# A change to a kernel

A Trainium2 kernel in raw Bass. Each change is traced through the code before it is run; then its result is given, and at the end why.

## The inputs

From the reference program:

~~~python
D_MODEL = 1024
BATCH = 1
SEQ = 256
DEPTH = 2
D_MIX = D_MODEL
GLA_HEADS = 4
GLA_DK = 64
GLA_DV = 128
GLA_QK = GLA_HEADS * GLA_DK
GLA_WIDTH = GLA_HEADS * GLA_DV
GLA_LOWRANK = 16
GLA_TAU = 16.0
GLA_CHUNK = 64
SSD_HEADS = 8
SSD_HEADDIM = 64
SSD_WIDTH = SSD_HEADS * SSD_HEADDIM
SSD_GROUPS = 2
SSD_STATE = 64
SSD_BC = SSD_GROUPS * SSD_STATE
SSD_CONV = 4
SSD_CONV_DIM = SSD_WIDTH + 2 * SSD_BC
SSD_CHUNK = 128
D_FF = 3584
N_EXPERTS = 8
TOP_K = 2
EPS = 1e-6
IN_SIZES = (GLA_QK, GLA_QK, GLA_WIDTH, GLA_WIDTH, GLA_LOWRANK,
            SSD_WIDTH, SSD_WIDTH, SSD_BC, SSD_BC, SSD_HEADS)
IN_SPLITS = [int(s) for s in np.cumsum(IN_SIZES)[:-1]]
D_IN_PROJ = int(sum(IN_SIZES))
DEPTH_2 = 1
GRID_W = 64
CTX_LEN = 256
N_MOD = 6
D_HY = 512
HY_ORDER = 2
HY_BANDS = 16
HY_EMB = 1 + 2 * HY_BANDS
HY_FFN = 64
HY_DECAY_TARGET = 1e-2
HY_FAST_PCT = 0.3
HY_SLOW_PCT = 1.5
NA_HEADS = 8
HEAD_DIM = 64
D_NA = NA_HEADS * HEAD_DIM
WIN_ROWS = 8
WIN_COLS = 16
ROPE_THETA = 10000.0
def setup_inputs(seed=0):
    out = dict(first_inputs(seed))
    for name, value in second_inputs(seed + 1).items():
        if name != "x":
            out[name + "_2"] = value
    return out
def setup_inputs(seed=0):
    import zlib
    import numpy as np
    out = dict(_drawn_inputs(seed))
    spreads = {}
    factors = {'gla_norm_w': 3.875,
     'conv_b': 3.036,
     'ssd_norm_w': 3.441,
     'norm1_g_2': 3.35,
     'b_in_2': 2.815,
     'hy_conv_b_2': 3.485,
     'hy_f1_b_2': 4.127,
     'hy_f2_b_2': 3.364,
     'hy_f3_b_2': 3.024,
     'hy_sin_freq_2': 6.095,
     'q_norm_g_2': 8.0,
     'k_norm_g_2': 22.097,
     'na_rpb_2': 64.0,
     'norm2_g_2': 8.0,
     'peer_u_2': 2.783}
    for name, (base, spread) in spreads.items():
        noise = np.random.default_rng([zlib.crc32(name.encode()), seed]).standard_normal(out[name].shape)
        drawn = base * np.exp(spread * noise) if base else spread * noise
        out[name] = jnp.asarray(drawn.astype(out[name].dtype))
    for name, factor in factors.items():
        out[name] = (out[name] * factor).astype(out[name].dtype)
    return out
~~~

## The kernel

This version passes the check below. Parts that the changes do not touch are left out, as marked.

~~~python
import math
from collections import deque
from contextlib import ExitStack
from itertools import chain
import numpy as np
import concourse.bass as bass
from concourse import mybir
ALU = mybir.AluOpType
ACT = mybir.ActivationFunctionType
AX = mybir.AxisListType
F32 = mybir.dt.float32
U32 = mybir.dt.uint32
# ... lines 13 to 15 left out
D = 1024
L = 256
EPS = 1e-6
# ... lines 19 to 25 stand in the diff
    at, out = 0, {}
    for name, n in items:
# ... lines 28 to 43 left out
class Views:
    pass
# ... lines 46 to 54 left out
class Count:
    def __init__(self, sems):
        self.sems, self.at, self.counting = sems, {}, True
        self.restart()
    def restart(self):
        self.n = dict.fromkeys(self.sems, 0)
        self.stage(next(iter(self.sems)))
    def stage(self, name):
        self.name, self.sem = name, self.sems[name]
    def mark(self, inst, name=None):
        inst.then_inc(self.sem, 1)
        self.n[self.name] += 1
        if name is not None:
            self.at[name] = self.now
        return inst
    @property
    def now(self):
        return (self.sem, self.n[self.name])
    def __getitem__(self, name):
        return self.at.get(name, (self.sem, 1)) if self.counting else self.at[name]
class Psum:
    def __init__(self, banks):
        self.banks, self.emptied = banks, {}
        self.restart()
    def restart(self):
        self.n, self.held, self.bank, self.before = {}, {}, {}, {}
    def place(self, name, among=range(8)):
        n = self.n.get(among, 0)
        i, self.n[among] = among[n % len(among)], n + 1
        self.before[name], self.held[i], self.bank[name] = self.held.get(i), name, self.banks[i]
        return self.banks[i]
# ... lines 86 to 106 stand in the diff
ASIDE = (2, 3, 6, 7)
NOWN = 7
def row_places():
    turn, had, out = deque(range(NOWN + 4)), {}, []
# ... lines 111 to 120 left out
def program(nc, T):
    with ExitStack() as ctx:
        def sb(name, n, dt=F32):
            return ctx.enter_context(nc.sbuf_tensor(name, [128, n], dt))[:, :]
        def sem(name):
            return ctx.enter_context(nc.semaphore(name))
        P = Count({s: sem(f"pe_{s}") for s in STAGES})
        V = Count({s: sem(f"dve_{s}") for s in STAGES})
        A = Count({s: sem(f"act_{s}") for s in STAGES})
        G = Count({s: sem(f"pool_{s}") for s in STAGES})
# ... lines 131 to 133 left out
        xT = sb("xT", 2048).rearrange("p (k t) -> p k t", k=8)
        mods = sb("mods", 4 * 48)
        small = sb("small", 32)
        accb = sb("accb", 1024)
        selb = sb("sel", 1024)
        with ExitStack() as stage:
            hflat = stage.enter_context(nc.sbuf_tensor("h", [128, 2048], F32))[:, :]
            slots = [stage.enter_context(nc.sbuf_tensor(f"ring{i}", [128, SLOT], F32))[:, :] for i in range(NSLOT)]
            arena = stage.enter_context(nc.sbuf_tensor("arena", [128, ARENA], F32))[:, :]
        hflat_r = sb("h_r", 2048, F32R)
        slots_r = [sb(f"ring_r{i}", SLOT, F32R) for i in range(NSLOT)]
# ... lines 145 to 154 stand in the diff
                                                      ("pv", "x", "cs", "wide", "sel", "ms")]
        row_sems = [sem(f"rows{i}_gathered") for i in range(NROWS)]
        in_c, in_c2, in_c2_again = [(sem(f"{n}_loaded"), 16 * k) for n, k in (("c", 1), ("c2", 2), ("c2_again", 1))]
        in_ctx, in_hc = (sem("ctx_loaded"), 16), (sem("hc_loaded"), 16)
        out_stored = (sem("out_stored"), 16)
        def pvc(name, i=0, n=1, rows=128):
            o = PV[name][0] + i
            return pv[0:rows, o:o + n]
# ... lines 163 to 170 left out
        def v4(x, k):
            return x.rearrange("p (k t) -> p k t", k=k)
        class Arena:
            def __init__(self, limit=ARENA):
                self.at, self.limit = 0, limit
            def __call__(self, n):
                a, self.at = self.at, self.at + n
                assert self.at <= self.limit, (self.at, self.limit)
                return arena[:, a:a + n]
        ident, ones, bones = cst("ident"), cst("ones"), cst("bones")
        m2 = mods[:, 96:192].rearrange("p (c m) -> p c m", c=2)
        mod = [mods[:, 0:48], mods[:, 48:96], m2[:, 0, :], m2[:, 1, :]]
        scr_end = arena[:, ARENA - 3336:ARENA - 1024]
# ... lines 184 to 202 stand in the diff
            xbc = buf(6 * 259)
            m.xbc = xbc.rearrange("p (k t) -> p k t", k=6)
# ... lines 205 to 227 left out
            m.rr1 = hflat[:, 512:768]
            m.yT = v4(xbc[:, 0:1024], 4)
# ... lines 230 to 245 stand in the diff
                return arena_r[:, o:o + n], arena_r[:, o + n:o + 2 * n]
            m.htm = v4(buf(2048), 2)
            xg = [(hflat_r[:, 0:1024], hflat_r[:, 1024:2048]), both(1024)]
# ... lines 249 to 315 left out
        def row_buffer(i):
# ... lines 317 to 321 left out
            used = P["pq", 2 * n + 1] if n < 4 else P["pscore", 7]
            return slots[s][:, 2048 * h:2048 * h + 2048], P["rows", had] if had is not None else used
        mx, fm, mo, se2, pr = mixer_memory(), ffn_memory(), moe_memory(), second_memory(), peer_memory()
        def moe_units(turn):
            for i in range(57):
                if i < 56:
                    for w in ("mg", "mu"):
                        for h in range(2):
                            yield w, turn, i, h
# ... lines 331 to 337 stand in the diff
        def rows_of(name, n=4, cols=D):
            return v4(ring.buf[name][:, 0:n * cols], n)
        def acc(m):
            return ps.banks[m // 2][:, 256 * (m % 2):256 * (m % 2) + 256]
        def half(b, j):
            return b[:, 256 * j:256 * j + 256]
# ... lines 344 to 352 stand in the diff
            for n in range(4):
                load_ada(ada0[n])
            for l in range(2):
                hidden = list(behind[f"mix{l}"])
# ... lines 357 to 364 left out
                load(("w_in", l, "g"), T[f"w_g{l}"])
                for t in hidden:
                    load_ada(t)
# ... lines 368 to 405 stand in the diff
            e.dma_start(hc, T["hc"]).then_inc(in_hc[0], 16)
# ... lines 407 to 415 left out
            hidden = list(behind["second"])
            for n in range(8, 10):
                load(("w_in2", 512 * n), T["w_in2"][n])
                load_ada(hidden.pop(0))
            for t in hidden:
                load_ada(t)
# ... lines 422 to 428 stand in the diff
            for n in range(4):
                load(("w_pq", n), T["w_pq"][n])
            load("keys", T["keysT"])
            e.wait_ge(*V["out"])
            e.dma_start(T["out"].rearrange("(k p) t -> p k t", p=128), xT).then_inc(out_stored[0], 16)
            e.wait_ge(*out_stored)
        def pe(e):
            def bank(name, among=range(8)):
                b = ps.place(name, among)
                if ps.free(name):
                    e.wait_ge(*ps.free(name))
                return b
            def summed(out, pairs):
                for i, (a, b) in enumerate(pairs):
                    last = e.matmul(out, a, b, start=(i == 0), stop=(i == len(pairs) - 1))
                return last
            def turned(b, ins):
                at = 0
                for x in ins:
                    k, m = x.shape
# ... lines 449 to 454 stand in the diff
                ring.emptied[name] = P.now
# ... lines 456 to 462 left out
            def norm(name, n=8):
                b = bank(name)
                e.wait_ge(*A[name, "squares"])
                P.mark(summed(b[:, 0:256], [(ones, sq_of[name][:, k, :]) for k in range(n)]), name)
# ... lines 467 to 472 left out
            def mixer(l):
# ... lines 474 to 478 left out
                e.wait_ge(*A["hT", "norm1", l])
# ... lines 480 to 621 left out
            def dense_ffn():
# ... lines 623 to 651 stand in the diff
            def route():
# ... lines 653 to 655 left out
                e.wait_ge(*A["hT", "norm2", 1])
# ... lines 657 to 668 left out
                summed(b[:, 8:16], [(ones, m.m8[:, 0:8]), (cst("tri"), m.m8[:, 8:16])])
# ... lines 670 to 679 stand in the diff
                    for q in range(2):
# ... lines 681 to 686 left out
                    b = bank(("pw", turn, x), WORK)
# ... lines 688 to 694 stand in the diff
                    for h in range(2):
                        high, low = (v4(p, 4) for p in split((w, turn, i, h)))
                        for k in range(4):
# ... lines 698 to 704 stand in the diff
                        for n in range(2):
                            bank(("my", turn, x, n), (3 + n,))
                    e.wait_ge(*V["act low", turn, i])
                    for h in range(2):
                        high, low = (v4(p, 2) for p in split(("md", turn, i, h)))
                        for j in range(2):
                            acts = m.ath[:, 2 * h + j, :], m.atl[:, 2 * h + j, :]
                            for n in range(2):
                                c = slice(512 * n, 512 * n + 512)
# ... lines 714 to 720 stand in the diff
                    for p in pairs:
# ... lines 722 to 727 left out
                for i in range(56):
                    x, f = divmod(i, 7)
                    if f == 0:
                        e.wait_ge(*V["xg low", turn, x])
# ... lines 732 to 762 left out
            with e.Else():
                e.sem_inc(P.sem, P.n["moe2"])
# ... lines 765 to 772 left out
            def piece(c0, i, n, rhs, ready):
                def f():
# ... lines 775 to 778 left out
                    e.wait_ge(*A[ready])
# ... lines 780 to 786 left out
            def piece_tm(i, rhs, ready):
                def f():
# ... lines 789 to 792 left out
                    e.wait_ge(*A[ready])
# ... lines 794 to 805 left out
            for i, (wname, rows) in enumerate((("f1w", 33), ("f2w", 64), ("f3w", 64))):
# ... lines 807 to 809 left out
                src = hcc("feats", rows=33) if i == 0 else m.ha[0:64, :]
# ... lines 811 to 921 left out
            def query(h, quarters=range(4)):
                tile = cols_of(("w_pq", h // 2))
                for i in quarters:
                    if i == 0:
                        arrived(("w_pq", h // 2))
                        e.wait_ge(*A["hT peer"])
# ... lines 928 to 958 left out
            for t in range(2):
                for q in range(2):
                    bank(("peer", t, q), (2 * t + q,))
                for n in range(32):
# ... lines 963 to 969 left out
                    for j in range(4):
                        rows = row_buffer(4 * g + j)[0]
                        for c in range(8):
                            last = e.matmul(ps.banks[2 * t + c // 4][:, 128 * (c % 4):128 * (c % 4) + 128],
                                            rows[:, 1024 + 128 * c:1152 + 128 * c], m.diag[g % 2][:, j, :],
                                            start=(n == 0 and j == 0 and c % 4 == 0), stop=(n == 31 and j == 3),
                                            skip_group_check=True)
# ... lines 977 to 979 left out
        def dve(e):
            def v(inst, name=None):
                V.mark(inst, name)
                e.wait_ge(*V.now)
# ... lines 984 to 988 left out
            def rstd(name, src, scale, out):
                v(e.tensor_scalar(out, src, scale, EPS, ALU.mult, ALU.add))
                emptied(name)
# ... lines 992 to 999 stand in the diff
                else:
                    v(e.scalar_tensor_tensor(gs, sc, 1.0, g, ALU.add, ALU.mult))
# ... lines 1002 to 1020 stand in the diff
            V.stage("ada")
            e.wait_ge(*in_pv)
            some(ada(ada0[0]), 4)
# ... lines 1024 to 1026 left out
            def mixer(l):
                m = mx
                V.stage(f"mix{l}")
                hidden = chain.from_iterable(ada(t) for t in behind[f"mix{l}"])
# ... lines 1031 to 1059 left out
                e.wait_ge(*G["zero", l])
# ... lines 1061 to 1133 left out
                for n in range(3):
# ... lines 1135 to 1137 left out
                    for h in range(4):
                        r = slice(64 * (h % 2), 64 * (h % 2) + 64)
                        at = 256 * (h // 2) + 128 * (h % 2)
                        src = b[r, at:at + 128]
# ... lines 1142 to 1157 left out
                e.wait_ge(*G["zero2", l])
# ... lines 1159 to 1183 left out
                for i in range(4):
                    e.wait_ge(*P["mix", l, 2 * i + 1])
                    for mm in (2 * i, 2 * i + 1):
                        residual(acc(mm), mod[l][:, 16:24], mm)
                    emptied(("mix", l, i))
                V.at["x", "mix", l] = V.now
# ... lines 1190 to 1204 stand in the diff
                for i in range(4):
                    emptied(("ff", i))
                V.at["x", "ffn"] = V.now
# ... lines 1208 to 1238 left out
            def experts(turn):
# ... lines 1240 to 1258 left out
                    emptied(("pw", turn, x))
# ... lines 1260 to 1266 stand in the diff
                    v(e.tensor_tensor(m.atl, v4(ps.bank["mt", turn, i], 4), m.ath.bitcast(F32), ALU.subtract),
                      ("act low", turn, i))
# ... lines 1269 to 1279 left out
                for i in range(56):
# ... lines 1281 to 1294 left out
                    e.wait_ge(*P["mu", turn, i, 1])
                    e.wait_ge(*A["msil", turn, i])
                    v(e.tensor_tensor(m.acts[i % 2], m.acts[i % 2], ps.bank["mu", turn, i], ALU.mult), ("mact", turn, i))
# ... lines 1298 to 1305 left out
            for l in range(2):
# ... lines 1307 to 1313 stand in the diff
            experts(0)
            V.at["moe done"] = V.now
# ... lines 1316 to 1320 left out
            with e.Else():
                e.sem_inc(V.sem, V.n["moe2"])
# ... lines 1323 to 1359 left out
            e.wait_ge(*G["zh"])
# ... lines 1361 to 1404 left out
            e.wait_ge(*G["kp zero"])
# ... lines 1406 to 1427 left out
            e.wait_ge(*ring.loaded["bias"])
# ... lines 1429 to 1431 left out
            hidden = chain.from_iterable(ada(t) for t in behind["second"])
# ... lines 1433 to 1490 left out
            def gates(t, h):
                gate = m.gate[t][:, 16 * h:16 * h + 16]
# ... lines 1493 to 1533 left out
        def act(e):
            def a(out, src, func, name=None, **kw):
                A.mark(e.activation(out, src, func, **kw), name)
                e.wait_ge(*A.now)
# ... lines 1538 to 1542 left out
            def root(name, out):
                e.wait_ge(*V["rstd", name])
# ... lines 1545 to 1555 stand in the diff
            A.stage("ada")
# ... lines 1557 to 1559 left out
            def mixer(l):
# ... lines 1561 to 1614 left out
                a(m.ysq, m.yT, ACT.Square, ("ysq", l))
# ... lines 1616 to 1632 stand in the diff
                e.wait_ge(*in_c2_again)
                a(accb, accb, ACT.Silu, "silu c2 again")
# ... lines 1635 to 1641 left out
            def experts(turn):
                m = mo
                def gathered(x):
                    for q in range(2):
                        b = taken(("xg", turn, x, q))
                        if q == 0 and x > 1:
                            e.wait_ge(*P["mu", turn, 7 * (x - 2) + 6, 1])
                        a(m.xgh[x % 2][:, 4 * q:4 * q + 4, :], v4(b, 4), ACT.Copy, ("xg", turn, x, q))
# ... lines 1650 to 1659 stand in the diff
                        e.wait_ge(*P["md", turn, i - 1, 1])
                    a(m.ath, v4(b, 4), ACT.Copy, ("act high", turn, i))
                def down(x):
                    e.wait_ge(*P["md", turn, 7 * x + 6, 1])
# ... lines 1664 to 1672 left out
                for i in range(56):
# ... lines 1674 to 1682 left out
                    e.wait_ge(*P["mg", turn, i, 1])
# ... lines 1684 to 1697 left out
            for l in range(2):
# ... lines 1699 to 1702 left out
                    e.wait_ge(*V["x", "ffn"])
# ... lines 1704 to 1715 stand in the diff
            experts(0)
            A.at["moe done"] = A.now
# ... lines 1718 to 1722 left out
            with e.Else():
                e.sem_inc(A.sem, A.n["moe2"])
# ... lines 1725 to 1729 left out
            e.wait_ge(*V["first done"])
# ... lines 1731 to 1778 left out
            e.wait_ge(*G["kcp zero"])
# ... lines 1780 to 1813 left out
            e.wait_ge(*V["x", "second"])
# ... lines 1815 to 1825 left out
            def exp_gates(t, h):
                gate = m.gate[t][:, 16 * h:16 * h + 16]
# ... lines 1828 to 1852 left out
        def pool(e):
            def g(inst, name=None):
                G.mark(inst, name)
                e.wait_ge(*G.now)
            m = mx
            for l in range(2):
                G.stage(f"mix{l}")
                e.wait_ge(*A["hT", "norm1", l])
# ... lines 1861 to 1866 left out
            e.wait_ge(*V["first done"])
# ... lines 1868 to 1875 left out
            for i in range(256):
# ... lines 1877 to 1879 left out
                base, freed = row_buffer(i)
# ... lines 1881 to 1891 stand in the diff
        block = ctx.enter_context(nc.Block())
# ... lines 1893 to 1944 left out
def kernel(**x):
# ... lines 1946 to 1991 left out
    bias = x["na_rpb_2"][0][:, dr, dcx].reshape(8, 2, 128, 256).transpose(2, 1, 0, 3).reshape(128, 4096)
    def cols(w, n=512):
        k, m = w.shape
        return w.reshape(k // 128, 128, m // n, n).transpose(2, 1, 0, 3).reshape(m // n, 128, k // 128 * n)
# ... lines 1996 to 1998 left out
        return w.reshape(-1, 4, 128, 1024).transpose(0, 2, 1, 3).reshape(-1, 128, 4096)
# ... lines 2000 to 2006 stand in the diff
        "moe_w_down": downs(x["moe_w_down"][0].reshape(-1, 1024)),
        "w_ada": turned(x["w_ada_2"][0]), "w_in2": cols(x["w_in_2"][0]), "f4w": x["hy_f4_w_2"][0],
# ... lines 2009 to 2018 left out
        for name, at in (("qk", 0), ("v", 512), ("g", 1024), ("z", 1552), ("xs", 2064)):
# ... lines 2020 to 2022 left out
    ins, T = {}, {}
# ... lines 2024 to 2026 left out
        T[name] = nc.dram_tensor(f"in_{name}", a.shape, mybir.dt.from_np(a.dtype), kind="ExternalInput").ap()
# ... lines 2028 to 2031 left out
~~~

## The check

Each version is built for the chip and then run in the instruction-level simulator with its race detector on. The run must end, and the outputs must be finite and agree with the reference within bounds. A version can fail by a data race, a semaphore race, a deadlock, NaN or inf, wrong values, a read of memory that it has not written, or a refusal by the build. The simulator fills memory that was never written with NaN and refuses most reads of bytes that still belong to an earlier tile. The race detector takes semaphore waits and drains, with what follows from them, as order. Queue order serves between TensorE's matmuls and transposes, except in the row-tile case below; on another engine it does not order a compute instruction's write after an earlier compute instruction's read, whatever the distance. It also counts as data races, when nothing orders them, two engines on one PSUM bank and 32-partition quadrant, reads included; two matmuls from different row tiles of one tiling mode into one bank and quadrant; and two Pool instructions in which different Q7 cores both read or both write the same 16 partitions, the cores being counted from each operand's start partition. A wait on an engine's compute instruction covers its earlier compute instructions. Most reads of SBUF or PSUM bytes last written under another tensor's name are refused, padding included.

## Change 1, to the kernel above

~~~diff
--- before.py
+++ after.py
@@ -19,7 +19,6 @@
 SLOT = 4096
 NSLOT = 5
 ARENA = 22848
-NPART = 10
 NHIGH = 6
 BIG = -3.0e38
 def layout(items):
@@ -86,21 +85,33 @@
     def free(self, name):
         return self.emptied.get(self.before[name])
 class Ring:
-    def __init__(self, bufs, sems):
-        self.bufs, self.sems, self.emptied, self.loaded, self.buf, self.slot = bufs, sems, {}, {}, {}, {}
+    def __init__(self, bufs, halves, sems):
+        self.bufs, self.halves, self.sems = bufs, halves, sems
+        self.emptied, self.loaded, self.buf, self.slot, self.half = {}, {}, {}, {}, {}
         self.restart()
     def restart(self):
         self.n, self.order, self.held, self.before = 0, list(range(len(self.bufs))), {}, {}
-        self.bytes = [0] * len(self.bufs)
+        self.bytes = [0] * len(self.halves)
+    def take(self, name, s, halves):
+        self.bytes[halves[0]] += 16
+        self.before[name] = list(dict.fromkeys(self.held[h] for h in halves if h in self.held))
+        for h in halves:
+            self.held[h] = name
+        self.loaded[name] = (self.sems[halves[0]], self.bytes[halves[0]])
+        return self.sems[halves[0]]
     def place(self, name):
-        s = self.order[self.n % len(self.order)]
+        s = self.order[self.n // 2 % len(self.order)]
+        self.n += 2
+        self.buf[name], self.slot[name] = self.bufs[s], s
+        return self.bufs[s], self.take(name, s, (2 * s, 2 * s + 1))
+    def place_half(self, name):
+        s = self.order[self.n // 2 % len(self.order)]
+        h = 2 * s + self.n % 2
         self.n += 1
-        self.bytes[s] += 16
-        self.before[name], self.held[s], self.buf[name], self.slot[name] = self.held.get(s), name, self.bufs[s], s
-        self.loaded[name] = (self.sems[s], self.bytes[s])
-        return self.bufs[s], self.sems[s]
+        self.buf[name], self.half[name] = self.halves[h], h
+        return self.halves[h], self.take(name, s, (h,))
     def free(self, name):
-        return self.emptied.get(self.before[name])
+        return [self.emptied[x] for x in self.before[name] if x in self.emptied]
 STAGES = ("ada", "norm0", "mix0", "ffn0", "norm1", "mix1", "moe", "moe2", "second", "peer")
 HALF = (4, 5, 6, 7)
 WORK = (5, 6, 7)
@@ -145,10 +156,9 @@
         arena_r = sb("arena_r", ARENA, F32R)
         hT = hflat.rearrange("p (k t) -> p k t", k=8)
         hc = arena[:, ARENA - NHC:ARENA]
-        ring = Ring(slots,
-                    [sem(f"ring{i}_loaded") for i in range(NSLOT)])
-        parts = Ring([slots[i // 2][:, 2048 * (i % 2):2048 * (i % 2) + 2048] for i in range(NPART)],
-                     [sem(f"part{i}_loaded") for i in range(NPART)])
+        ring = Ring(slots, [s[:, c:c + 2048] for s in slots for c in (0, 2048)],
+                    [sem(f"ring{i}_{h}_loaded") for i in range(NSLOT) for h in range(2)])
+        ring_low = [s[:, c:c + 2048] for s in slots_r for c in (0, 2048)]
         psum = ctx.enter_context(nc.psum_tensor("ps", [128, 4096], F32))[:, :]
         ps = Psum([psum[:, 512 * i:512 * i + 512] for i in range(8)])
         in_pv, in_x, in_cs, in_wide, in_sel, in_ms = [(sem(f"{n}_loaded"), 16) for n in
@@ -184,19 +194,22 @@
         class Ada:
             def __init__(self, name, w, n, s, ready, bias, outs, waste):
                 self.name, self.w, self.n, self.s, self.ready = (name, n), w[n], n, s, ready
+                self.names = [self.name]
                 self.bias, self.outs, self.waste = bias, outs, waste
+            def by_halves(self):
+                self.names = [(*self.name, h) for h in range(2)]
+                return self
         waste = arena[:, ARENA - 1024:ARENA]
-        cond0, cond1, cond2 = accb, arena[:, 2560:3584], arena[:, 3584:4608]
+        cond0, cond1, cond2 = accb, scr_end[:, 0:1024], scr_end[:, 1024:2048]
         ada0 = [Ada("ada0", T["ada_w0"], n, [cond0], "silu c", "ada_b0", [mod[0]], waste) for n in range(12)]
         ada1 = [Ada("ada1", T["ada_w1"], n, [cond0], "silu c", "ada_b1", [mod[1]], waste) for n in range(12)]
         ada2 = [Ada("ada2", T["w_ada"], n, [cond1, cond2], "silu c2", "b_ada", [m2[:, 0, :], m2[:, 1, :]], waste)
                 for n in range(4)]
         ada2 += [Ada("ada2", T["w_ada"], n, [accb], "silu c2 again", "b_ada", [m2[:, 0, :]], selb)
                  for n in range(4, 12)]
-        behind = {"mix0": ada0[4:10], "ffn0": ada0[10:12] + ada1[0:2], "mix1": ada1[8:12], "second": ada2[4:12]}
-        for n in range(4):
-            behind["ffn0"] += [ada1[2 + n], ada2[n]]
-        behind["ffn0"] += ada1[6:8]
+        behind = {"mix0": ada0[4:10], "mix1": ada1[6:12], "second": ada2[4:12]}
+        behind["ffn0"] = [t.by_halves() for t in (*ada0[10:12], ada2[0], ada1[0], ada2[1], ada1[1], ada2[2], ada1[2],
+                                                  ada2[3], *ada1[3:6])]
         def mixer_memory():
             buf, m = Arena(), Views()
             m.zT, m.merged = v4(buf(1024), 4), v4(buf(2048), 8)
@@ -230,16 +243,25 @@
             m.osq, m.orr, m.ysq = v4(kep_, 4), v4(ktp_, 4), v4(xdt_, 4)
             return m
         def ffn_memory():
-            buf, m = Arena(), Views()
-            m.acts = [v4(buf(1024), 4) for _ in range(2)]
-            m.sil = [buf(256) for _ in range(2)]
+            buf, m = Arena(ARENA - 3336), Views()
+            def both(n):
+                o = buf.at
+                buf(2 * n)
+                return arena_r[:, o:o + n], arena_r[:, o + n:o + 2 * n]
+            buf(NHIGH * 2048)
+            m.high = [arena_r[:, 2048 * i:2048 * i + 2048] for i in range(NHIGH)]
+            acts = [both(1024) for _ in range(2)]
+            m.acth, m.actl = ([v4(x[i], 4) for x in acts] for i in range(2))
+            at = buf.at
+            m.h = v4(buf(2048), 8)
+            m.hh, m.hl = v4(hflat_r, 8), v4(arena_r[:, at:at + 2048], 8)
+            m.sil = v4(buf(1024), 4)
             return m
         def moe_memory():
             buf, m = Arena(), Views()
             m.rw = pvc("router", 0, 64).rearrange("p (k e) -> p k e", k=8)
             buf(NHIGH * 2048)
             m.high = [arena_r[:, 2048 * i:2048 * i + 2048] for i in range(NHIGH)]
-            m.low = [slots_r[i // 2][:, 2048 * (i % 2):2048 * (i % 2) + 2048] for i in range(NPART)]
             def both(n):
                 o = buf.at
                 buf(2 * n)
@@ -331,7 +353,18 @@
                 if i:
                     for h in range(2):
                         yield "md", turn, i - 1, h
+        def ffn_units():
+            for f in range(8):
+                if f < 7:
+                    for h in range(2):
+                        for w in ("gate", "up"):
+                            yield w, f, h
+                if f:
+                    for h in range(2):
+                        yield "down", f - 1, h
         units = [u for turn in range(2) for u in moe_units(turn)]
+        dense = list(ffn_units())
+        dense_at = {u: n for n, u in enumerate(dense)}
         unit_at = {u: n for n, u in enumerate(units)}
         def cols_of(name, n=512):
             return v4(ring.buf[name][:, 0:8 * n], 8)
@@ -344,9 +377,14 @@
         def sp(e):
             def load(name, src, rows=128):
                 base, loaded = ring.place(name)
-                if ring.free(name):
-                    e.wait_ge(*ring.free(name))
+                for used in ring.free(name):
+                    e.wait_ge(*used)
                 e.dma_start(base[0:rows, 0:src.shape[1]], src).then_inc(loaded, 16)
+            def load_half(name, src):
+                base, loaded = ring.place_half(name)
+                for used in ring.free(name):
+                    e.wait_ge(*used)
+                e.dma_start(base, src).then_inc(loaded, 16)
             def load_ada(t):
                 load(t.name, t.w)
             e.dma_start(xT, T["xT"].rearrange("p (k t) -> p k t", k=8)).then_inc(in_x[0], 16)
@@ -368,38 +406,33 @@
                 for n in range(2):
                     load(("w_out", l, n), T[f"w_out{l}"][n])
                 if l == 0:
-                    hidden = list(behind["ffn0"])
-                    for f in range(7):
-                        load(("gate", f), T["ffn_w_gate"][f])
-                        load(("up", f), T["ffn_w_up"][f])
-                        load_ada(hidden[2 * f])
-                        load_ada(hidden[2 * f + 1])
-                        if f:
-                            load(("down", f - 1), T["ffn_w_down"][f - 1])
-                    load(("down", 6), T["ffn_w_down"][6])
+                    hidden = [(name, t.w[:, 2048 * h:2048 * h + 2048]) for t in behind["ffn0"]
+                              for h, name in enumerate(t.names)]
+                    for f in range(8):
+                        for h in range(2):
+                            if f < 7:
+                                load_half(("gate", f, h), T["ffn_w_gate"][2 * f + h])
+                                load_half(("up", f, h), T["ffn_w_up"][2 * f + h])
+                            for _ in range(min(len(hidden), 2 - (h and 0 < f < 5))):
+                                load_half(*hidden.pop(0))
+                        for h in range(2):
+                            if f:
+                                load_half(("down", f - 1, h), T["ffn_w_down"][f - 1][:, 2048 * h:2048 * h + 2048])
             def experts(turn):
                 for unit in moe_units(turn):
                     w, _, i, h = unit
-                    base, loaded = parts.place(unit)
-                    if parts.free(unit):
-                        e.wait_ge(*parts.free(unit))
-                    elif unit_at[unit] % 2 == 0:
-                        tile = ring.held[parts.slot[unit] // 2]
-                        if tile in ring.emptied:
-                            e.wait_ge(*ring.emptied[tile])
-                    e.dma_start(base, T[{"mg": "moe_w_gate", "mu": "moe_w_up", "md": "moe_w_down"}[w]][i][
-                        :, 2048 * h:2048 * h + 2048]).then_inc(loaded, 16)
-            parts.order = [2 * ((ring.n + i) % NSLOT) + j for i in range(NSLOT) for j in range(2)]
+                    load_half(unit, T[{"mg": "moe_w_gate", "mu": "moe_w_up", "md": "moe_w_down"}[w]][i][
+                        :, 2048 * h:2048 * h + 2048])
             experts(0)
             e.wait_ge(*P["moe done"])
             e.wait_ge(*V["moe done"])
             e.wait_ge(*A["moe done"])
-            n0 = list(parts.bytes)
+            n0 = list(ring.bytes)
             with e.If(e.value_load(mo.over, min_val=0, max_val=1)):
                 experts(1)
             with e.Else():
-                for s, (at, to) in enumerate(zip(n0, parts.bytes)):
-                    e.sem_inc(parts.sems[s], to - at)
+                for s, (at, to) in enumerate(zip(n0, ring.bytes)):
+                    e.sem_inc(ring.sems[s], to - at)
             e.wait_ge(*P["norm done"])
             e.wait_ge(*V["first done"])
             e.wait_ge(*A["norm done"])
@@ -422,7 +455,7 @@
             for name in ("w_hy", "w_na"):
                 for n in range(2):
                     load((name, n), T[name][n])
-            at = ring.n % (NSLOT - 1)
+            at = ring.n // 2 % (NSLOT - 1)
             ring.order, ring.n = ring.order[at:] + ring.order[:at] + [kept], 0
             for n in range(2):
                 load(("w_out2", n), T["w_out2"][n])
@@ -449,6 +482,10 @@
                     last = e.transpose(b[0:m, at:at + k], x, ident[0:k, 0:k])
                     at += k
                 return last
+            def three(out, xs, ws, start, stop):
+                e.matmul(out, xs[0], ws[0], start=start, stop=False, skip_group_check=True)
+                e.matmul(out, xs[0], ws[1], start=False, stop=False, skip_group_check=True)
+                return e.matmul(out, xs[1], ws[0], start=False, stop=stop, skip_group_check=True)
             def arrived(name):
                 e.wait_ge(*ring.loaded[name])
             def done(name):
@@ -623,29 +660,39 @@
                 P.stage("ffn0")
                 for i in range(4):
                     bank(("ff", i), (i,))
+                def split(*unit):
+                    e.wait_ge(*V["low", unit])
+                    return fm.high[dense_at[unit] % NHIGH], ring_low[ring.half[unit]]
                 def down(f):
-                    arrived(("down", f))
-                    e.wait_ge(*V["act", f, 3])
-                    tile = rows_of(("down", f))
-                    for j in range(4):
-                        for m in range(8):
-                            last = e.matmul(acc(m), tile[:, j, 128 * m:128 * m + 128], fm.acts[f % 2][:, j, :],
-                                            start=(f == 0 and j == 0 and m % 2 == 0), stop=(f == 6 and j == 3),
-                                            skip_group_check=True)
-                    P.mark(last, ("down", f))
-                    done(("down", f))
-                e.wait_ge(*A["hT", "norm2", 0])
+                    e.wait_ge(*V["act low", f, 3])
+                    for h in range(2):
+                        high, low = (v4(p, 2) for p in split("down", f, h))
+                        for j in range(2):
+                            acts = fm.acth[f % 2][:, 2 * h + j, :], fm.actl[f % 2][:, 2 * h + j, :]
+                            for m in range(8):
+                                c = slice(128 * m, 128 * m + 128)
+                                last = three(acc(m), (high[:, j, c], low[:, j, c]), acts,
+                                             f == 0 and h == 0 and j == 0 and m % 2 == 0,
+                                             f == 6 and h == 1 and j == 1)
+                        P.mark(last, ("down", f))
+                        done(("down", f, h))
+                def first(w, f, j, out):
+                    high, low = (v4(p, 8) for p in split(w, f, j // 2))
+                    c = slice(128 * (j % 2), 128 * (j % 2) + 128)
+                    for k in range(8):
+                        if f == 0 and j == 0 and w == "gate":
+                            e.wait_ge(*V["h low", k])
+                        last = three(out, (high[:, k, c], low[:, k, c]), (fm.hh[:, k, :], fm.hl[:, k, :]),
+                                     k == 0, k == 7)
+                    return last
                 for f in range(7):
-                    gate, up = cols_of(("gate", f)), cols_of(("up", f))
-                    arrived(("gate", f))
-                    arrived(("up", f))
                     for j in range(4):
                         b = bank(("gu", f, j), HALF)
-                        c = slice(128 * j, 128 * j + 128)
-                        summed(b[:, 0:256], [(gate[:, k, c], hT[:, k, :]) for k in range(8)])
-                        P.mark(summed(b[:, 256:512], [(up[:, k, c], hT[:, k, :]) for k in range(8)]), ("gu", f, j))
-                    done(("gate", f))
-                    done(("up", f))
+                        first("gate", f, j, b[:, 0:256])
+                        P.mark(first("up", f, j, b[:, 256:512]), ("gu", f, j))
+                        if j % 2:
+                            done(("gate", f, j // 2))
+                            done(("up", f, j // 2))
                     if f:
                         down(f - 1)
                 down(6)
@@ -670,10 +717,6 @@
                 P.mark(summed(b[:, 16:24], [(ones, m.m8[:, 0:8]), (ones, m.m8[:, 8:16])]), "places")
             def experts(turn):
                 m = mo
-                def three(out, xs, ws, start, stop):
-                    e.matmul(out, xs[0], ws[0], start=start, stop=False, skip_group_check=True)
-                    e.matmul(out, xs[0], ws[1], start=False, stop=False, skip_group_check=True)
-                    return e.matmul(out, xs[1], ws[0], start=False, stop=stop, skip_group_check=True)
                 def prepare(x):
                     e.wait_ge(*A["htm"])
                     e.wait_ge(*V["onehot", turn, x])
@@ -688,7 +731,7 @@
                     P.mark(turned(b, [m.scat[x % 2][:, t, :] for t in range(2)]), ("pw", turn, x))
                 def split(unit):
                     e.wait_ge(*V["low", unit])
-                    return m.high[unit_at[unit] % NHIGH], m.low[parts.slot[unit]]
+                    return m.high[unit_at[unit] % NHIGH], ring_low[ring.half[unit]]
                 def first(w, i):
                     x = i // 7
                     b = bank((w, turn, i), (0 if w == "mg" else 1,))
@@ -698,7 +741,7 @@
                             xs = m.xgh[x % 2][:, 4 * h + k, :], m.xgl[x % 2][:, 4 * h + k, :]
                             last = three(b, xs, (high[:, k, :], low[:, k, :]), h == 0 and k == 0, h == 1 and k == 3)
                         P.mark(last, (w, turn, i, h))
-                        parts.emptied[w, turn, i, h] = P.now
+                        done((w, turn, i, h))
                 def down(i):
                     x, f = divmod(i, 7)
                     if f == 0:
@@ -714,7 +757,7 @@
                                 last = three(ps.banks[3 + n], acts, (high[:, j, c], low[:, j, c]),
                                              f == 0 and h == 0 and j == 0, f == 6 and h == 1 and j == 1)
                         P.mark(last, ("md", turn, i, h))
-                        parts.emptied["md", turn, i, h] = P.now
+                        done(("md", turn, i, h))
                 def combine(x, pairs):
                     e.wait_ge(*A["ysb", turn, x])
                     e.wait_ge(*V["pw", turn, x])
@@ -992,8 +1035,12 @@
                 v(e.reciprocal(out, out), ("rstd", name))
             def norm(name, src, g, sc, dst, scratch, first=False):
                 r, gs = scratch[:, 2048:2304], scratch[:, 2304:2312]
+                if name == ("norm2", 0):
+                    dense_low("gate", 0, 0)
                 if not first:
                     rstd(name, taken(name)[:, 0:256], 1.0 / D, r)
+                if name == ("norm2", 0):
+                    dense_low("up", 0, 0)
                 e.wait_ge(*A["root", name])
                 if sc is None:
                     v(e.tensor_copy(gs, g))
@@ -1002,19 +1049,33 @@
                 for k in range(8):
                     v(e.scalar_tensor_tensor(dst[:, k, :], src[:, k, :], gs[:, k:k + 1], r, ALU.mult, ALU.mult),
                       ("scaled", name, k))
+                    if name == ("norm2", 0) and k:
+                        h_low(k - 1)
+                if name == ("norm2", 0):
+                    h_low(7)
+            def h_low(k):
+                e.wait_ge(*A["h high", k])
+                v(e.scalar_tensor_tensor(fm.hl[:, k, :], fm.h[:, k, :], mod[0][:, 24 + k:25 + k],
+                                         fm.hh[:, k, :].bitcast(F32), ALU.add, ALU.subtract), ("h low", k))
+            def dense_low(*unit):
+                e.wait_ge(*A["high", unit])
+                v(e.tensor_tensor(ring_low[ring.half[unit]], ring.buf[unit],
+                                  fm.high[dense_at[unit] % NHIGH].bitcast(F32), ALU.subtract), ("low", unit))
             def residual(src, gate, m):
                 v(e.scalar_tensor_tensor(xT[:, m, :], src, gate[:, m:m + 1], xT[:, m, :], ALU.mult, ALU.add))
             def ada(t):
-                tile = v4(ring.buf[t.name], 4)
-                e.wait_ge(*ring.loaded[t.name])
-                e.wait_ge(*A[t.ready])
-                for m in range(4):
-                    o = 4 * t.n + m
-                    for s, out in zip(t.s, t.outs):
-                        v(e.tensor_tensor_reduce(t.waste, tile[:, m, :], s, 1.0, pvc(t.bias, o), ALU.mult, ALU.add,
-                                                 out[:, o:o + 1]))
-                        ring.emptied[t.name] = V.now
-                        yield
+                n = 4 // len(t.names)
+                for h, name in enumerate(t.names):
+                    tile = v4(ring.buf[name], n)
+                    e.wait_ge(*ring.loaded[name])
+                    e.wait_ge(*A[t.ready])
+                    for m in range(n):
+                        o = 4 * t.n + n * h + m
+                        for s, out in zip(t.s, t.outs):
+                            v(e.tensor_tensor_reduce(t.waste, tile[:, m, :], s, 1.0, pvc(t.bias, o), ALU.mult,
+                                                     ALU.add, out[:, o:o + 1]))
+                            ring.emptied[name] = V.now
+                            yield
             def some(pieces, n):
                 for _ in range(n):
                     next(pieces, None)
@@ -1190,15 +1251,29 @@
             def dense_ffn():
                 V.stage("ffn0")
                 hidden = chain.from_iterable(ada(t) for t in behind["ffn0"])
+                dense_low("gate", 0, 1)
+                dense_low("up", 0, 1)
                 for f in range(7):
+                    if f:
+                        dense_low("down", f - 1, 0)
+                        dense_low("down", f - 1, 1)
                     if f > 1:
                         e.wait_ge(*P["down", f - 2])
                     for j in range(4):
                         e.wait_ge(*A["sil", f, j])
-                        v(e.tensor_tensor(fm.acts[f % 2][:, j, :], fm.sil[j % 2], ps.bank["gu", f, j][:, 256:512],
+                        v(e.tensor_tensor(fm.sil[:, j, :], fm.sil[:, j, :], ps.bank["gu", f, j][:, 256:512],
                                           ALU.mult), ("act", f, j))
                         emptied(("gu", f, j))
-                        some(hidden, 3 if 2 <= f < 6 else 2)
+                        some(hidden, 2 + (f > 0 and j == 3))
+                        e.wait_ge(*A["act high", f, j])
+                        v(e.tensor_tensor(fm.actl[f % 2][:, j, :], fm.sil[:, j, :],
+                                          fm.acth[f % 2][:, j, :].bitcast(F32), ALU.subtract), ("act low", f, j))
+                        if j % 2 and f < 6:
+                            dense_low("gate", f + 1, j // 2)
+                            dense_low("up", f + 1, j // 2)
+                some(hidden, 99)
+                dense_low("down", 6, 0)
+                dense_low("down", 6, 1)
                 e.wait_ge(*P["down", 6])
                 for m in range(8):
                     residual(acc(m), mod[0][:, 40:48], m)
@@ -1260,7 +1335,7 @@
                 def low(w, i, h):
                     unit = (w, turn, i, h)
                     e.wait_ge(*A["high", unit])
-                    v(e.tensor_tensor(m.low[parts.slot[unit]], parts.buf[unit],
+                    v(e.tensor_tensor(ring_low[ring.half[unit]], ring.buf[unit],
                                       m.high[unit_at[unit] % NHIGH].bitcast(F32), ALU.subtract), ("low", unit))
                 def act_low(i):
                     e.wait_ge(*A["act high", turn, i])
@@ -1307,7 +1382,7 @@
                 V.stage(f"norm{l}")
                 norm(("norm1", l), xT, pvc(f"norm1_w{l}", 0, 8), mod[l][:, 8:16], hT, scr_end, l == 0)
                 mixer(l)
-                norm(("norm2", l), xT, pvc(f"norm2_w{l}", 0, 8), mod[l][:, 32:40], hT, scr_end)
+                norm(("norm2", l), xT, pvc(f"norm2_w{l}", 0, 8), mod[l][:, 32:40], hT if l else fm.h, scr_end)
                 if l == 0:
                     dense_ffn()
             route()
@@ -1545,11 +1620,23 @@
                 a(out, out, ACT.Sqrt, ("root", name))
             def norm(name, src, sh, dst, scratch, done):
                 a(v4(scratch[:, 0:2048], 8), src, ACT.Square, (name, "squares"))
+                if name == ("norm2", 0):
+                    dense_high("gate", 0, 0)
+                    dense_high("up", 0, 0)
                 root(name, scratch[:, 2048:2304])
                 if sh is not None:
                     for k in range(8):
                         e.wait_ge(*V["scaled", name, k])
-                        a(dst[:, k, :], dst[:, k, :], ACT.Identity, done, bias=sh[:, k:k + 1])
+                        if name == ("norm2", 0):
+                            a(fm.hh[:, k, :], dst[:, k, :], ACT.Identity, ("h high", k), bias=sh[:, k:k + 1])
+                        else:
+                            a(dst[:, k, :], dst[:, k, :], ACT.Identity, done, bias=sh[:, k:k + 1])
+            def dense_high(*unit):
+                n = dense_at[unit]
+                e.wait_ge(*ring.loaded[unit])
+                if n >= NHIGH:
+                    e.wait_ge(*ring.emptied[dense[n - NHIGH]])
+                a(fm.high[n % NHIGH], ring.buf[unit], ACT.Copy, ("high", unit))
             e.dma_start(pv[:, 0:NNARROW], T["pv"][:, 0:NNARROW]).then_inc(in_pv[0], 16)
             e.dma_start(cond0, T["cond"][0]).then_inc(in_c[0], 16)
             e.dma_start(cs, T["cs"]).then_inc(in_cs[0], 16)
@@ -1616,17 +1703,32 @@
                 root(("ynorm", l), m.rr1)
             def dense_ffn():
                 A.stage("ffn0")
-                e.wait_ge(*in_c2)
-                for cond in (cond1, cond2):
-                    a(cond, cond, ACT.Silu, "silu c2")
+                for cond, src in ((cond1, T["cond"][1]), (cond2, T["cond"][2])):
+                    e.dma_start(cond, src).then_inc(in_c2[0], 16)
+                dense_high("gate", 0, 1)
+                dense_high("up", 0, 1)
                 for f in range(7):
+                    if f:
+                        dense_high("down", f - 1, 0)
+                        dense_high("down", f - 1, 1)
+                    if f > 1:
+                        e.wait_ge(*P["down", f - 2])
                     for j in range(4):
                         b = taken(("gu", f, j))
-                        if j > 1:
-                            e.wait_ge(*V["act", f, j - 2])
-                        elif f:
-                            e.wait_ge(*V["act", f - 1, j + 2])
-                        a(fm.sil[j % 2], b[:, 0:256], ACT.Silu, ("sil", f, j))
+                        if f:
+                            e.wait_ge(*V["act low", f - 1, j])
+                        a(fm.sil[:, j, :], b[:, 0:256], ACT.Silu, ("sil", f, j))
+                        e.wait_ge(*V["act", f, j])
+                        a(fm.acth[f % 2][:, j, :], fm.sil[:, j, :], ACT.Copy, ("act high", f, j))
+                        if j % 2 and f < 6:
+                            dense_high("gate", f + 1, j // 2)
+                            dense_high("up", f + 1, j // 2)
+                    if f == 0:
+                        e.wait_ge(*in_c2)
+                        for cond in (cond1, cond2):
+                            a(cond, cond, ACT.Silu, "silu c2")
+                dense_high("down", 6, 0)
+                dense_high("down", 6, 1)
             def route():
                 m = mo
                 A.stage("moe")
@@ -1650,10 +1752,10 @@
                 def high(w, i, h):
                     unit = (w, turn, i, h)
                     n = unit_at[unit]
-                    e.wait_ge(*parts.loaded[unit])
+                    e.wait_ge(*ring.loaded[unit])
                     if n >= NHIGH:
                         e.wait_ge(*P[units[n - NHIGH]])
-                    a(m.high[n % NHIGH], parts.buf[unit], ACT.Copy, ("high", unit))
+                    a(m.high[n % NHIGH], ring.buf[unit], ACT.Copy, ("high", unit))
                 def act_high(i):
                     b = taken(("mt", turn, i))
                     if i:
@@ -1704,12 +1806,9 @@
                 norm(("norm1", l), xT, mod[l][:, 0:8], hT, scr_end, ("hT", "norm1", l))
                 mixer(l)
                 e.wait_ge(*V["x", "mix", l])
-                if l == 0:
-                    for cond, src in ((cond1, T["cond"][1]), (cond2, T["cond"][2])):
-                        e.dma_start(cond, src).then_inc(in_c2[0], 16)
-                else:
+                if l:
                     e.dma_start(accb, T["cond"][1]).then_inc(in_c2_again[0], 16)
-                norm(("norm2", l), xT, mod[l][:, 24:32], hT, scr_end, ("hT", "norm2", l))
+                norm(("norm2", l), xT, mod[l][:, 24:32], hT if l else fm.h, scr_end, ("hT", "norm2", l))
                 if l == 0:
                     dense_ffn()
             route()
@@ -1881,11 +1980,11 @@
                 e.wait_ge(*freed)
                 e.indirect_dma_start(base, None, T["uv"], bass.IndirectOffsetOnAxis(
                     m.index[t][:, n:n + 1], 0)).then_inc(row_sems[ROWS[i][0]], 16)
-        for x in (P, V, A, G, ps, ring, parts):
+        for x in (P, V, A, G, ps, ring):
             x.restart()
         for engine in (sp, pe, dve, act, pool):
             engine(Tally())
-        for x in (P, V, A, G, ps, ring, parts):
+        for x in (P, V, A, G, ps, ring):
             x.restart()
         for x in (P, V, A, G):
             x.counting = False
@@ -2000,7 +2099,7 @@
     arrays = {
         "pv": pv, "cs": cs, "ms": ms, "hc": hc, "sel": sel, "xT": x["x"][0].T.reshape(8, 128, 256).transpose(1, 0, 2).reshape(128, 2048),
          "ctxT": x["ctx_2"][0].T,
-        "ffn_w_gate": cols(x["ffn_w_gate"][0]), "ffn_w_up": cols(x["ffn_w_up"][0]),
+        "ffn_w_gate": cols(x["ffn_w_gate"][0], 256), "ffn_w_up": cols(x["ffn_w_up"][0], 256),
         "ffn_w_down": downs(x["ffn_w_down"][0]),
         "moe_w_gate": np.concatenate([cols(w) for w in x["moe_w_gate"][0]]),
         "moe_w_up": np.concatenate([cols(w) for w in x["moe_w_up"][0]]),
~~~

### Trace

1. Hunks, in order.
- `Ring` now keeps 10 halves with one semaphore each. `place` takes two halves and `place_half` one; `free` returns a list. `parts` goes.
- `cond1`/`cond2` move to `scr_end[:, 0:2048]`.
- `behind["ffn0"]` becomes 12 tiles by halves; `mix1` gets `ada1[6:12]`.
- `ffn_memory` holds six high buffers, split activations, `h`/`hl` on the same arena bytes, `hh` on `hflat_r`, and `sil`.
- `ffn_units`/`dense_at` give the dense order.
- SP loads the FFN by halves, and the MoE through `ring`.
- PE uses `three` on high/low parts over banks 0-3 and HALF.
- DVE gains `dense_low`, `h_low`, a halved `ada` and a new piece count.
- ACT gains `dense_high`, with the cond DMAs and "silu c2" moved.
- Host gate/up use `cols(..., 256)`.

2. Arena space. 6*2048 + 2*2048 + 2048 + 1024 = 19456 words. The limit is 22848 - 3336 = 19512, so it fits by 56 words. The scratch `scr_end` starts at 19512 and `waste` at 21824, so neither is overlapped.

3. Are the new conds written over live bytes? Their DMAs follow `norm(("norm2", 0))` on ACT. That norm waited `V["rstd", name]`, which follows PE's read of the squares. `r` and `gs` begin at column 2048 of the scratch, outside both conds. This closes.

4. h path. DVE writes `fm.h[k]` and waits. ACT waits `V["scaled", name, k]` and writes `fm.hh[k]`. `h_low` waits `A["h high", k]`, reads `fm.h` and writes `fm.hl` over the same elements. PE waits `V["h low", k]` on its first pass. The reads are under the names last written (`arena` for h, `arena_r` for hl, `h_r` for hh). Ordered.

5. PSUM. Gate and up each start in one bank, but up's start comes after gate's group is complete, so clearing bits does no harm and the data stay. `acc(m)` starts only for even m at f=0, h=0, j=0; odd m finds its bits clear and overwrites. Correct.

6. High buffers. The dense order is g00,u00,g01,u01 (0-3), g10,u10,g11,u11 (4-7), d00,d01 (8,9), g20.. (10-13), d10,d11 (14,15). ACT issues in that order. Unit 6 waits for unit 0, which PE frees at f=0, j=1. Unit 8 waits for 2, freed after f=0, j=3. Unit 14 waits for 8, freed in `down(0)`, which needs only `act low` 0,3 and the d00/d01 lows. No cycle arises from these six buffers.

7. Ring order of SP in the FFN. Let A0..A11 be the entries of `behind["ffn0"]`: A0,A1 = ada0[10],[11]; A2 = ada2[0]; A3 = ada1[0]; A4 = ada2[1]. The hidden count is `2 - (h and 0 < f < 5)`.
- f=0: 0 g00, 1 u00, 2 A0h0, 3 A0h1, 4 g01, 5 u01, 6 A1h0, 7 A1h1.
- f=1: 8 g10, 9 u10, 10 A2h0, 11 A2h1, 12 g11, 13 u11, 14 A3h0, 15 d00, 16 d01.
- f=2: 17 g20, 18 u20, 19 A3h1, 20 A4h0, 21 g21, 22 u21, 23 A4h1, 24 d10, 25 d11.
Hidden halves total 4 + 4*3 + 4 + 4 = 24, and the whole FFN has 66 halves, so parity is kept for `place`. With ten halves, load i waits for the release of load i-10.

8. DVE pieces. ada0/ada1 tiles give 4 pieces (2 per half). ada2[0..3] have two outputs, so 8 pieces (4 per half). The count is `2 + (f > 0 and j == 3)`, so f=0 takes 8 and f=1 takes 2+2+2+3 = 9. Pieces 1-8 are A0,A1; 9-16 are A2; 17 is A3h0 with m=0; 18 is A3h0 with m=1.

9. Do the f=0 and f=1 trips run? g11 (load 12) waits for A0h0, pieces 1-2, done at j=0. d01 (load 16) waits for A1h0, pieces 5-6, done at f=0, j=2. g21 (load 21) waits for A2h1, pieces 13-16, finished at f=1, j=3 before DVE waits for `A["act high", 1, 3]`. "silu c2", needed by piece 9, is issued by ACT after its f=0 loop without needing f=1 of DVE. These trips proceed.

10. Can d10 arrive at f=2? It is load 24, into the half held by load 14, A3h0. SP waits `ring.emptied` of that name. The tally pass leaves it at its last assignment, `ring.emptied[name] = V.now` at m=1, which is piece 18. After f=1 DVE has issued 17 pieces. At f=2 it first executes `dense_low("down", f - 1, 0)`, which begins with `e.wait_ge(*A["high", unit])`. ACT's `dense_high("down", 1, 0)` begins with `e.wait_ge(*ring.loaded[unit])`. Piece 18 is issued only at f=2, j=0, behind that `dense_low`. Hence DVE waits for ACT, ACT for the DMA, SP for DVE's piece 18: a closed cycle.

11. Could anything else release A3h0? Only `ada` assigns its `emptied`, and `ring.order` is not rotated inside the FFN. The starting n is even and does not affect the distance of ten. DVE's instructions are in order, so piece 18 cannot overtake. The same shape recurs: d20 is load 33, waits for load 23 = A4h1 (pieces 25-28), while only 26 have been issued before f=3.

12. Remaining places. MoE units use the same `ring.emptied`, with `P[units[...]]` for the high buffers. The Else branch compensates every half's semaphore. Gate/up of 256 columns give 2048 per half, matching `v4(p, 8)`. How mix1 spreads its 24 pieces is in lines left out.

13. Weighing. No race or illegal operand was found before f=2 in the printed lines. The cycle over d10 is independent of timing. The forecast is that the kernel stops in the dense FFN, with DVE, ACT and SP waiting on one another for ever.

Verdict before the run: it deadlocks (chance of passing: 4 in 100).

### Result

The version deadlocked.

~~~text
DeadlockException: Deadlock detected!
simulate(): machine quiescent with 49 timeline(s) still parked — deadlock:
  core 0 I-114: parked on SemWait { wait: SyncWait { sync_type: semaphore, id: 113, ant_name: Some("dve_ffn0"), wait_mode: sem_ge_imm, wait_value: Some(9), wait_reg: None }, receive_overhead_ns: 0 }
  core 0 I-19081: parked on SemWait { wait: SyncWait { sync_type: semaphore, id: 126, ant_name: Some("act_moe"), wait_mode: sem_ge_imm, wait_value: Some(18), wait_reg: None }, receive_overhead_ns: 7 }
  core 0 I-2343: parked on SemWait { wait: SyncWait { sync_type: semaphore, id: 113, ant_name: Some("dve_ffn0"), wait_mode: sem_ge_imm, wait_value: Some(11), wait_reg: None }, receive_overhead_ns: 29 }
~~~

## Trying a fix

The message shows an earlier stop than step 10. DVE stands at `A["act high", 0, 0]` with `dve_ffn0` at 5: two lows, one act, two pieces. Its wait, I-19081, asks for `act_moe` 18, because `experts` marks `("act high", turn, i)` and the tally keeps the last entry of an equal key. SP then lacks 9 (A0h1, for u11) and PE 11 (low of g10). The change's names `("act high", f, j)` and `("act low", f, j)` both collide for f 0 and 1, so the dense pair needs its own names; its five uses are all printed. Step 10's cycle lies behind: before f=2 to f=6 the pieces must reach 18, 28, 36, 44 and 56, against 17, 26, 35, 44 and 53. Counting three at j=2 also gives 18, 28, 38, 48, 58.

~~~diff
--- before.py
+++ after.py
@@ -665,5 +665,5 @@
                     return fm.high[dense_at[unit] % NHIGH], ring_low[ring.half[unit]]
                 def down(f):
-                    e.wait_ge(*V["act low", f, 3])
+                    e.wait_ge(*V["dense act low", f, 3])
                     for h in range(2):
                         high, low = (v4(p, 2) for p in split("down", f, h))
@@ -1265,8 +1265,8 @@
                                           ALU.mult), ("act", f, j))
                         emptied(("gu", f, j))
-                        some(hidden, 2 + (f > 0 and j == 3))
-                        e.wait_ge(*A["act high", f, j])
+                        some(hidden, 2 + (f > 0 and j > 1))
+                        e.wait_ge(*A["dense act high", f, j])
                         v(e.tensor_tensor(fm.actl[f % 2][:, j, :], fm.sil[:, j, :],
-                                          fm.acth[f % 2][:, j, :].bitcast(F32), ALU.subtract), ("act low", f, j))
+                                          fm.acth[f % 2][:, j, :].bitcast(F32), ALU.subtract), ("dense act low", f, j))
                         if j % 2 and f < 6:
                             dense_low("gate", f + 1, j // 2)
@@ -1717,8 +1717,8 @@
                         b = taken(("gu", f, j))
                         if f:
-                            e.wait_ge(*V["act low", f - 1, j])
+                            e.wait_ge(*V["dense act low", f - 1, j])
                         a(fm.sil[:, j, :], b[:, 0:256], ACT.Silu, ("sil", f, j))
                         e.wait_ge(*V["act", f, j])
-                        a(fm.acth[f % 2][:, j, :], fm.sil[:, j, :], ACT.Copy, ("act high", f, j))
+                        a(fm.acth[f % 2][:, j, :], fm.sil[:, j, :], ACT.Copy, ("dense act high", f, j))
                         if j % 2 and f < 6:
                             dense_high("gate", f + 1, j // 2)
~~~

The dense waits now resolve to the dense stage. The larger piece count releases each hidden half before a down half needs its place, through load 65. The added pieces read halves whose own loads need only earlier releases: piece 37 needs load 37, freed by f=3, j=1, and piece 57 needs load 56, freed by piece 48. All 64 pieces are issued by f=6, j=2. A further name clash or fault in left-out lines, notably in `mix1`, remains the risk. Chance of passing: 82 in 100.

The patched version passed the check.

The run confirms that the renames and the new piece count together let the program end with right values; it was not run on a chip. No run separates the renames from the piece count, so the cycle over d10 stays an argument from the code. The patch cures the fault and adds no order between engines. It gives up no part of the change: many of the hidden pieces, from piece 15 on, only come earlier, and `some(hidden, 99)`, which had two left to issue, then finds none.

## Why change 1 failed

The rule is in `Count`: `mark` overwrites `self.at[name]` and `restart` keeps `at`, so a wait emitted before its marker takes the last value that the tally left for an equal key, and a wait emitted after all the marks takes the last of them. Before the change the dense FFN marked neither `("act high", f, j)` nor `("act low", f, j)`, so it did not share these names with the experts. The emitted waits are unsatisfiable, so a chip would hang too, as the Trainium skill's page on debugging hangs says of such waits.

The trace in hindsight. The outcome was reached by a wrong cause: the run stopped at f=0, j=0, before the cycle over d10. Step 10 decided the forecast; its arithmetic holds (17 pieces issued, piece 18 needed), but no run shows it, and the patched version lacks that fault. Step 6, "needs only `act low` 0,3", is false: in the emitted program that name is the experts' mark. Step 9, "These trips proceed", is false: DVE stops after two pieces of f=0. Step 13's stop over d10 is false for the same reason. The patched version passed with `mix1` as it was, so the doubt of step 12 about its pieces came to nothing in the simulator.

To carry over. When a change adds named marks to a counter whose tally pass keeps the last value per name, compare each new key, with its index ranges, with the keys that the same counter marks in every other stage: a later mark of an equal key replaces the earlier one, whichever of the two is new. Then count the pieces issued before each load that needs their slot.
